# A change to a kernel

A Trainium2 kernel in raw Bass. Each change is traced through the code before it is run; then its result is given, and at the end why.

## The inputs

From the reference program:

~~~python
D_MODEL = 1024
BATCH = 1
SEQ = 512
DEPTH = 2
DEC_BATCH = 1
DEC_SEQ = 64
PAST_LEN = 512
CHUNK = 64
N_A_LAYERS = DEPTH // 2
N_B_LAYERS = DEPTH - N_A_LAYERS
M_HEADS = 8
M_DV = D_MODEL // M_HEADS
M_DK = M_DV // 2
M_IN = 2 * M_HEADS * M_DK + 2 * D_MODEL + 2 * M_HEADS
A_HEADS = 8
A_DH = D_MODEL // (2 * A_HEADS)
N_BUCKETS = 32
MAX_DISTANCE = 128
Q_BLOCK = 128
D_FF = -(-8 * D_MODEL // (3 * 256)) * 256
EPS = 1e-6
NEG_BIG = -1e30
kernel_name = 'yoco_mlstm_diffattn_stream_step'
_drawn_inputs = setup_inputs
def setup_inputs(seed: int = 0) -> dict:
    key = jax.random.key(seed)
    ks = jax.random.split(key, 40)
    def nrm(k, shape, scale):
        return jax.random.normal(k, shape, jnp.float32) * scale
    def gain(k, shape):
        return 1.0 + nrm(k, shape, 0.02)
    fan = D_MODEL ** -0.5
    b_in = nrm(ks[12], (N_A_LAYERS, M_HEADS), 0.1)
    b_f = jnp.linspace(3.0, 6.0, M_HEADS, dtype=jnp.float32)[None, :] + nrm(ks[13], (N_A_LAYERS, M_HEADS), 0.1)
    return {
        'x_prompt': nrm(ks[0], (BATCH, SEQ, D_MODEL), 1.0),
        'x_sample': nrm(ks[1], (DEC_BATCH, DEC_SEQ, D_MODEL), 1.0),
        'c_prompt': nrm(ks[2], (BATCH, D_MODEL), 1.0),
        'c_sample': nrm(ks[3], (DEC_BATCH, D_MODEL), 1.0),
        'state_mlstm_C': nrm(ks[4], (N_A_LAYERS, DEC_BATCH, M_HEADS, M_DK, M_DV), 0.1),
        'state_mlstm_n': nrm(ks[5], (N_A_LAYERS, DEC_BATCH, M_HEADS, M_DK), 0.1),
        'state_mlstm_m': jax.random.uniform(ks[6], (N_A_LAYERS, DEC_BATCH, M_HEADS), jnp.float32, 0.0, 2.0),
        'cache_k': nrm(ks[7], (DEC_BATCH, PAST_LEN, A_HEADS, 2, A_DH), 1.0),
        'cache_v': nrm(ks[8], (DEC_BATCH, PAST_LEN, A_HEADS, 2 * A_DH), 1.0),
        'ada_w': nrm(ks[9], (DEPTH, D_MODEL, 6 * D_MODEL), 0.5 * fan),
        'ada_b': nrm(ks[10], (DEPTH, 6 * D_MODEL), 0.02),
        'norm_g': gain(ks[11], (DEPTH, 2, D_MODEL)),
        'mlstm_w_in': nrm(ks[14], (N_A_LAYERS, D_MODEL, M_IN), fan),
        'mlstm_b_gates': jnp.concatenate([b_in, b_f], axis=-1),
        'mlstm_head_g': gain(ks[15], (N_A_LAYERS, M_HEADS, M_DV)),
        'mlstm_w_out': nrm(ks[16], (N_A_LAYERS, D_MODEL, D_MODEL), fan),
        'kv_norm_g': gain(ks[17], (D_MODEL,)),
        'w_k': nrm(ks[18], (D_MODEL, D_MODEL), fan),
        'w_v': nrm(ks[19], (D_MODEL, D_MODEL), fan),
        'k_norm_g': gain(ks[20], (A_DH,)),
        'attn_w_q': nrm(ks[21], (N_B_LAYERS, D_MODEL, D_MODEL), fan),
        'q_norm_g': gain(ks[22], (N_B_LAYERS, A_DH)),
        'attn_lambda': nrm(ks[23], (N_B_LAYERS, 4, A_DH), 0.1),
        'attn_head_g': gain(ks[24], (N_B_LAYERS, 2 * A_DH)),
        'attn_w_o': nrm(ks[25], (N_B_LAYERS, D_MODEL, D_MODEL), fan),
        'rel_bias': nrm(ks[26], (N_BUCKETS, A_HEADS), 0.5),
        'ffn_w_gate': nrm(ks[27], (DEPTH, D_MODEL, D_FF), fan),
        'ffn_w_up': nrm(ks[28], (DEPTH, D_MODEL, D_FF), fan),
        'ffn_w_down': nrm(ks[29], (DEPTH, D_FF, D_MODEL), D_FF ** -0.5),
    }
def setup_inputs(seed=0):
    import zlib
    import numpy as np
    out = dict(_drawn_inputs(seed))
    spreads = {}
    factors = {'mlstm_head_g': 8.0,
     'kv_norm_g': 2.85,
     'k_norm_g': 2.943,
     'q_norm_g': 8.0,
     'attn_head_g': 99.202,
     'cache_v': 35.438}
    for name, (base, spread) in spreads.items():
        noise = np.random.default_rng([zlib.crc32(name.encode()), seed]).standard_normal(out[name].shape)
        drawn = base * np.exp(spread * noise) if base else spread * noise
        out[name] = __import__('jax').numpy.asarray(drawn.astype(out[name].dtype))
    for name, factor in factors.items():
        out[name] = (out[name] * factor).astype(out[name].dtype)
    return out
~~~

## The kernel

This version passes the check below. Parts that the changes do not touch are left out, as marked.

~~~python
import math
from contextlib import ExitStack
import numpy as np
import concourse.bass as bass
from concourse import mybir
F32 = mybir.dt.float32
F32R = mybir.dt.float32r
ALU = mybir.AluOpType
ACT = mybir.ActivationFunctionType
AX = mybir.AxisListType
P = 128
D = 1024
KT = D // P
TP, TS = 512, 64
T = TP + TS
HT = T // 2
# ... lines 17 to 23 left out
FH = FT // 2
# ... lines 25 to 32 left out
FFN_HALF = 2 * FH + KT
U_AK = U_FFN0 + 2 * FFN_HALF
U_AQ0, U_AV, U_AQ, U_AO = U_AK + 8, U_AK + 10, U_AK + 16, U_AK + 24
U_FFN1 = U_AK + 32
def down_units():
    return [f + hf * FFN_HALF + 2 * FH for f in (U_FFN0, U_FFN1) for hf in range(2)]
# ... lines 39 to 52 left out
A_IN, A_HN, A_FFN0, A_KV, A_Q, A_O, A_FFN1 = range(7)
BUF = [0, 1, 0, 1, 0, 0, 1]
# ... lines 55 to 68 left out
    def wait(self, but=0):
# ... lines 70 to 82 left out
def build(nc, x_in, cond, consts, small, oh_line, table, w_stream, w_down, ada_w, c0n_in, kcache, vcache,
          line_dram, y_out, cp_out, cs_out, m_out, k_out, vp_out, vs_out):
    with ExitStack() as ctx:
        sem = lambda name: ctx.enter_context(nc.semaphore(name))
# ... lines 87 to 190 left out
        def head_part(part, h, c0=0, c1=T):
            return (early_hi, early_lo)[part][h][:, c0:c1] if h < 4 else act[BUF[A_O]][part][:, h, c0:c1]
# ... lines 193 to 205 left out
        evac = [sem(f"evac{s}") for s in range(2)]
# ... lines 207 to 210 left out
        lo_ready = [sem(f"lo_ready{a}") for a in range(7)]
        waited = sem("waited")
        dve_step, act_step, pool_step = sem("dve_step"), sem("act_step"), sem("pool_step")
# ... lines 214 to 239 left out
        y_stored = sem("y_stored")
        mix_sum, mix_hi_ready, mix_lo_ready = sem("mix_sum"), sem("mix_hi_ready"), sem("mix_lo_ready")
        sum_ready, ring_hi, ring_lo, ring_used, last_done, first_kept, block_sum, block_read = (
            sem(n) for n in ("sum_ready", "ring_hi", "ring_lo", "ring_used", "last_done", "first_kept", "block_sum", "block_read"))
# ... lines 244 to 248 left out
        def product_used(eng, hf, g):
# ... lines 250 to 252 left out
            else:
                eng.wait_ge(unit_done, U_FFN1 + hf * FFN_HALF + 2 * FH + 2 * n + 2)
        def ring_free(eng, hf, g):
            if g >= 4:
                product_used(eng, hf, g - 4)
            else:
                eng.wait_ge(unit_done, U_FFN1 + hf * FFN_HALF + 2 * FH - (g < 2))
# ... lines 260 to 288 left out
        def wait_evac(eng, u0, i=0):
            if u0 // 2 > 0:
                eng.wait_ge(evac[u0 % 2], i + u0 // 2)
        def separate(eng):
            eng.sem_inc(waited, 1)
        @block.sync
        def _(sp):
# ... lines 296 to 420 left out
            for h in range(1, H):
                load_unit(U_AQ + 2 + h) if h < H - 2 else load_out(h - (H - 2))
                load_head(h)
                if h == 1:
                    sp.wait_ge(evac[1], (U_AQ + 2) // 2)
# ... lines 426 to 432 left out
            for hf in range(2):
                f, d = U_FFN1 + hf * FFN_HALF, U_FFN1 + hf * FFN_HALF + 2 * FH
# ... lines 435 to 445 left out
        def _(pool):
# ... lines 447 to 478 left out
            for h in range(-1, H):
# ... lines 480 to 483 left out
                if h >= 1:
# ... lines 485 to 487 left out
                    if 2 <= h <= 5:
                        pool.wait_ge(lo_ready[A_O], (0, 0, 1, 1, 3, 4)[h])
# ... lines 490 to 503 left out
            def sum_blocks(hf, n):
                d = U_FFN1 + hf * FFN_HALF + 2 * FH + 2 * n
# ... lines 506 to 523 left out
            for hf in range(2):
                f = U_FFN1 + hf * FFN_HALF
# ... lines 526 to 534 left out
        def _(pe):
            mm = pe.matmul
            def project(u0, i, parts, nk=KT, shift=0, ready=None, bank=None, k0=0, k1=None, weights=None):
                s = u0 % 2
                weights = weights or w_parts[s]
                b = 2 * s if bank is None else bank
                if k0 == 0:
                    pe.wait_ge(lo_split, i * 2 + (u0 + 1))
                    wait_evac(pe, u0, i)
                for k in range(k0, nk if k1 is None else k1):
                    if ready:
                        pe.wait_ge(ready[0], ready[1] + k)
                    for n, (wp, ap) in enumerate(SPLIT3):
                        for half in range(2):
                            n_cols = HT + 2 * (half and shift)
                            last = mm(psum[:, b + half, 0:n_cols], weights[wp][:, k, :],
                                      parts[ap][:, k, half * HT:half * HT + n_cols],
                                      start=(k == 0 and n == 0), stop=(k == nk - 1 and n == 2))
                if k1 is None:
                    last.then_inc(unit_done, 1)
# ... lines 555 to 568 left out
            def project_values(u0, a, tails, ada0=None, between=None, free=None, banks=(range(TT), range(TT))):
                parts = act[BUF[a]]
# ... lines 571 to 609 left out
            def first_step(k):
                if k == 0:
                    pe.wait_ge(line_done, 2)
                for u in range(2):
                    project(u, 0, act[0], ready=(lo_ready[A_IN], 1), k0=k, k1=k + 1 if k < KT - 1 else None)
# ... lines 615 to 629 left out
            project(U_Q + 1, 0, act[0], weights=w_q1)
            modulate(0)
            for p in range(1, 4):
                project(U_Q + 2 * p, 0, act[0])
                project(U_Q + 2 * p + 1, 0, act[0])
# ... lines 635 to 647 left out
            def turn_keys(tt):
# ... lines 649 to 651 left out
                if tt == 0:
                    pe.wait_ge(wexp_ready, 1)
                    pe.wait_ge(evac[0], 5)
                    pe.wait_ge(evac[1], 4)
# ... lines 656 to 706 left out
            for h in range(H):
# ... lines 708 to 710 left out
                if h >= 1:
                    pe.wait_ge(evac[(U_O + h - 1) % 2], (U_O + h - 1) // 2 + 1)
                project(U_O + h, 0, act[0], bank=0, k1=6)
                if h >= 1:
                    core_turn(h - 1)
                project(U_O + h, 0, act[0], bank=0, k0=6)
# ... lines 717 to 719 left out
                    pe.wait_ge(mod_ready, 1)
                if h % 2 == 1:
                    modulate(8 + h // 2)
                core_values(h)
            project(U_OUT, 0, act[1], ready=(lo_ready[A_HN], 1), k1=5)
            core_turn(H - 1)
            project(U_OUT, 0, act[1], ready=(lo_ready[A_HN], 1), k0=5, k1=KT - 1)
            project(U_OUT + 1, 0, act[1], k1=2)
            project(U_OUT, 0, act[1], ready=(lo_ready[A_HN], 1), k0=KT - 1)
            project(U_OUT + 1, 0, act[1], k0=2)
            pe.wait_ge(mod_ready, 2)
            modulate(12)
            for p in range(1, 4):
                project(U_OUT + 2 * p, 0, act[1])
                project(U_OUT + 2 * p + 1, 0, act[1])
                modulate(12 + p)
            def mixed(j, ap, k):
                even, odd = 2 * k, 2 * k + 1
                return (hid[ap][:, even, 0:HT],
                        hid[ap][:, odd, 0:HT],
                        hid[0][:, even, HT:T] if ap else mix_hi[:, 2, k],
                        hid[1][:, even, HT:T] if ap else mix_hi[:, 3, k],
                        (mix_lo if ap else mix_hi)[:, 0, k],
                        (mix_lo if ap else mix_hi)[:, 1, k],
                        hid[ap][:, odd, HT:T])[j]
            def out_pair(hf, n):
                d, tiles = U_FFN1 + hf * FFN_HALF + 2 * FH + 2 * n, FH * (2 + hf)
                b0, b1, b2 = ((4, 5, 6), (7, 0, 1))[n % 2]
                read = 32 * hf + 8 * n
                def product(j, bank, stop=True):
                    g = 7 * n + j
                    pe.wait_ge(ring_lo, 28 * hf + g + 1)
                    for k in range(MK):
                        for i, (wp, ap) in enumerate(SPLIT3):
                            last = mm(psum[:, bank, 0:HT], w_ring[:, (g + 2) % 4, wp, k, :], mixed(j, ap, k),
                                      start=(k == 0 and i == 0), stop=(stop and k == MK - 1 and i == 2))
                    return last
                def last_tile(j, half, bank, start=False):
                    for i, (wp, ap) in enumerate(SPLIT3):
                        last = mm(psum[:, bank, 0:HT], w_last[j][:, wp, :], hid[ap][:, 2 * MK, half * HT:(half + 1) * HT],
                                  start=(start and i == 0), stop=(i == 2))
                    return last
                if n >= 2:
                    pe.wait_ge(block_read, read - 16 + 8)
                elif n == 1:
                    pe.wait_ge(evac[0], (d - 3) // 2 + 1)
                if n == 0:
                    pe.wait_ge(hid_ready, tiles + 2 * MK - 1)
                product(0, b0).then_inc(ring_used, 1)
                if n == 0:
                    pe.wait_ge(hid_ready, tiles + 2 * MK)
                product(1, b1, stop=False).then_inc(ring_used, 1)
                if n == 0:
                    pe.wait_ge(mix_lo_ready, 2 * MK * (hf + 1))
                product(2, b2, stop=False).then_inc(ring_used, 1)
                if n == 0:
                    pe.wait_ge(hid_ready, tiles + FH)
                pe.wait_ge(lo_split, d + 1)
                last_tile(0, 0, b1)
                pe.wait_ge(lo_split, d + 2)
                last_tile(1, 0, b2)
                if n >= 1:
                    pe.wait_ge(block_read, read - 8 + 3)
                last_tile(1, 1, 3, start=True).then_inc(last_done, 1)
                pe.wait_ge(first_kept, 4 * hf + n + 1)
                product(3, b0).then_inc(ring_used, 1)
                pe.wait_ge(block_read, read + 1)
                product(4, b1).then_inc(ring_used, 1)
                pe.wait_ge(block_read, read + 2)
                product(5, b2).then_inc(ring_used, 1)
                pe.wait_ge(block_read, read + 4)
                product(6, b0, stop=False)
                last_tile(0, 1, b0).then_inc(unit_done, 2)
# ... lines 793 to 804 stand in the diff
                    loop(pe, FH - 1, hidden_pair)
                    for n in range(KT // 2):
                        out_pair(hf, n)
            def ffn(u0, a, norm, hid0):
                for hf in range(2):
                    f = u0 + hf * FFN_HALF
                    project(f, 0, act[BUF[a]], shift=1, ready=(lo_ready[a], 2) if hf == 0 else None)
                    if hf == 0:
                        pe.wait_ge(vn_ready, H)
                        norm_sums(norm)
                    project(f + 1, 0, act[BUF[a]], shift=1)
                    if hf == 1:
                        modulate_four(6)
                    def hidden_four(i):
                        for j in range(4):
                            project(f + 2 + j, i * 2, act[BUF[a]], shift=1)
                        modulate_four(7 * hf, i)
                    loop(pe, (FH - 1) // 2, hidden_four)
                    d = f + 2 * FH
                    project(d, 0, hid, nk=FH, ready=(hid_ready, hid0 + FH * hf + 1))
                    project(d + 1, 0, hid, nk=FH)
                    if hf == 0:
                        modulate_four(5)
                    def down_pair(i):
                        project(d + 2, i, hid, nk=FH)
                        project(d + 3, i, hid, nk=FH)
                    loop(pe, KT // 2 - 1, down_pair)
            ffn(U_FFN0, A_FFN0, N_FFN0, 0)
            def head_sums(c0, i=0):
                pe.wait_ge(ksq_ready, i * 2 + (c0 + 1))
                if c0 > 0:
                    pe.wait_ge(ky_ready, i * 2 + c0)
                    pe.wait_ge(kz_ready, i * 2 + c0)
                else:
                    pe.wait_ge(rstd_ready, 3)
                for half in range(2):
                    last = mm(psum[:, 6 + half, 0:HT], cst[:, C_BLK:C_BLK + P], ksq[:, half * HT:(half + 1) * HT],
                              start=True, stop=True)
                last.then_inc(kms_ready, 1)
            def att_scores(g):
                h, qt = divmod(g, 5)
                if qt == 0:
                    pe.wait_ge(stream_in[h % 2], 80 * (h // 2 + 1))
                    pe.wait_ge(k_ready, H + h + 1)
                if g >= 2:
                    pe.wait_ge(scored, g - 1)
                elif g == 0:
                    wait_evac(pe, U_AV + 4)
                else:
                    pe.wait_ge(v_tail, 4)
                b = 2 * ((g + 1) % 2)
                if qt < 4:
                    nk = (qt + 1) * P
                    for c in range(2):
                        r = slice(DK * c, DK * c + DK)
                        last = mm(psum[:, b + c, 0:nk], q_sb[r, h % 2, qt * P:(qt + 1) * P], kt_sb[h][r, 0:nk], start=True, stop=True)
                else:
                    for c in range(2):
                        r = slice(DK * c, DK * c + DK)
                        q = q_sb[r, h % 2, TP:T]
                        mm(psum[r, b, 0:HT], q, kc_sb[h % 2][r, 0:HT], start=True, stop=True)
                        mm(psum[r, b + 1, 0:PAST - HT], q, kc_sb[h % 2][r, HT:PAST], start=True, stop=True)
                        last = mm(psum[r, b + 1, PAST - HT:HT], q, kt_sb[h][r, TP:T], start=True, stop=True)
                last.then_inc(sc_mm, 1)
            project(U_AK, 0, act[1], ready=(lo_ready[A_KV], 1))
            pe.wait_ge(ms_read, 2)
            pe.wait_ge(y0_ready, 2)
            pe.wait_ge(mod_ready, 4)
            norm_sums(N_KV)
            for tt in range(TT):
                t0 = min(tt * P, T - P)
                last = mm(psum[:, 4, tt:tt + 1], tmp[:, 1, t0:t0 + P], cst[:, C_MEAN:C_MEAN + 1], start=True, stop=True)
            last.then_inc(ms_ready, 1)
            project(U_AK + 1, 0, act[1])
            head_sums(0)
            def key_pair(i):
                project(U_AK + 2, i, act[1])
                head_sums(1, i)
                project(U_AK + 3, i, act[1])
                head_sums(2, i)
            loop(pe, 3, key_pair)
            project(U_AQ0, 0, act[0], shift=1, ready=(lo_ready[A_Q], 2))
            head_sums(H - 1)
            project(U_AQ0 + 1, 0, act[0], shift=1)
# ... lines 889 to 981 left out
            def out_part(f):
# ... lines 983 to 985 left out
                if f == 0:
                    pe.wait_ge(evac[(U_AQ + 7) % 2], (U_AQ + 7) // 2 + 1)
                    pe.wait_ge(lo_ready[A_O], 4)
# ... lines 989 to 1052 left out
            for k in range(4):
                pe.wait_ge(lo_ready[A_O], 5 + k)
# ... lines 1055 to 1067 left out
        def _(sa):
# ... lines 1069 to 1082 left out
            def shift_hi(a, c):
                af(act[BUF[a]][0][:, :, T:TW], mod[:, c * KT:(c + 1) * KT, :], ACT.Copy).then_inc(hi_ready[a], 1)
            def scaled_hi(a, scale, m0, i=0):
                m = i * 2 + m0
                for g, c0, c1 in grp:
                    last = af(act[BUF[a]][0][:, m, c0:c1], x[:, m, c0:c1], ACT.Copy, scale=scale(m, g))
# ... lines 1089 to 1094 left out
            for tile, k0, k1 in ((cs_tiles[0], 0, 4), (cs_tiles[1], 4, 7), (cs_tiles[2], 7, 8)):
                af(tile[:, :, 0:2], cs_in[:, k0:k1, :], ACT.Silu).then_inc(silu_ready, 1)
# ... lines 1097 to 1112 left out
            af(as2(row(R_F)), psum[32:32 + H, 0:2, 0:HT], ACT.Identity,
               bias=sml[32:32 + H, S_BG:S_BG + 1]).then_inc(evac[0], 1)
# ... lines 1115 to 1119 left out
            for m in range(8):
                u = U_Q + m
                sa.wait_ge(unit_done, u + 1)
                af(as2(qk[:, m, :]), halves(2 * (u % 2)), ACT.Copy, scale=1.0 if m < 4 else DK ** -0.5).then_inc(evac[u % 2], 1)
# ... lines 1124 to 1133 left out
            def mixer_values(nh):
                sa.wait_ge(unit_done, U_V + 4 * nh + 4)
                for tt in (0, 1, 4) if nh == 0 else (4, 0, 1):
# ... lines 1137 to 1139 left out
                    if tt == 1:
                        last.then_inc(evac[0], 2)
# ... lines 1142 to 1176 left out
            for h in range(H + 1):
# ... lines 1178 to 1188 left out
                if h < H:
                    u = U_O + h
                    sa.wait_ge(unit_done, u + 1)
                    af(as2(sg[:, h % 2, :]), halves(0), ACT.Sigmoid).then_inc(evac[u % 2], 1)
# ... lines 1193 to 1202 left out
            def feed(u0, norm, feeds, ready=None):
                def pair(i):
                    for j in range(2):
                        if ready:
                            sa.wait_ge(ready, i * 2 + (j + 1))
                        else:
                            sa.wait_ge(evac[(u0 + j) % 2], i + ((u0 + j) // 2 + 1))
# ... lines 1210 to 1215 left out
            def hidden(c0, u0):
                def tile(i, first=False):
                    sa.wait_ge(evac[1], i + (u0 // 2 + 1))
# ... lines 1219 to 1228 left out
            def ring_part(hf, g):
                n, j = divmod(g, 7)
                d, name = U_FFN1 + hf * FFN_HALF + 2 * FH + 2 * n, PRODUCTS[j]
# ... lines 1232 to 1238 left out
            def hidden_mixed(hf):
                c0, u0 = FH * (2 + hf), U_FFN1 + hf * FFN_HALF
                def tile(i, odd, between=()):
                    sa.wait_ge(evac[1], i + (u0 // 2 + 1))
# ... lines 1243 to 1261 left out
                for g in range(7 * (KT // 2)):
                    n, j = divmod(g, 7)
                    if j == 0:
# ... lines 1265 to 1267 left out
                        else:
                            sa.wait_ge(block_read, 32 * hf + 8 * n - 4)
# ... lines 1270 to 1274 left out
            feed(U_OUT, N_FFN0, [(A_FFN0, gain_of(1))])
            norm_guess(N_FFN0)
            hidden(0, U_FFN0)
            sa.wait_ge(unit_done, U_FFN0 + FFN_HALF)
            hidden(FH, U_FFN0 + FFN_HALF)
            sa.wait_ge(mod_ready, 4)
            shift_hi(A_Q, LAYER)
            feed(U_FFN0 + FFN_HALF + 2 * FH, N_KV, [(A_KV, kv_gain), (A_Q, gain_of(2))])
            def kq_square(c, u):
                s = u % 2
                kq = kf[:, c % 2, :]
                sa.wait_ge(evac[s], u // 2 + 1)
# ... lines 1287 to 1304 left out
            def att_values_out(nh):
                sa.wait_ge(unit_done, U_AV + 4 * nh + 4)
                for tt in (0, 1, 4):
# ... lines 1308 to 1310 left out
                    if tt == 1:
                        last.then_inc(evac[0], 2)
# ... lines 1313 to 1350 left out
                    sa.wait_ge(ov_ready, h)
                af(tmp[:, 5, TP:T], psum[:, 4, 448:512], ACT.Copy)
            def out_prompt(h):
                af(tmp[:, 5, 0:TP], psum[:, 5, :], ACT.Copy).then_inc(o_out, 1)
                sa.wait_ge(o_out, h + 1)
                if h >= 1:
                    sa.wait_ge(oms_ready, h)
                af(tmp[:, 0, :], tmp[:, 5, :], ACT.Square).then_inc(osq_ready, 1)
            def z_sample(h):
                sa.wait_ge(oms_ready, h + 1)
                if h >= 1:
                    sa.wait_ge(ov_ready, h)
                af(tmp[:, 1, TP:T], psum[:, 4, 448:512], ACT.Identity, bias=EPSC, scale=D / P)
            def z_prompt(h):
                af(tmp[:, 1, 0:TP], psum[:, 6, :], ACT.Identity, bias=EPSC, scale=D / P).then_inc(oz_ready, 1)
            def head_guess(h):
                sa.wait_ge(oz_ready, h + 1)
                steps(af(tmp[:, 2, :], tmp[:, 1, :], ACT.Ln))
                steps.wait()
                af(tmp[:, 2, :], tmp[:, 2, :], ACT.Exp, scale=-0.5).then_inc(oy_ready, 1)
            def head_hi(h):
                if h == 0:
                    sa.wait_ge(kv_stored, 192)
                elif h == 1:
                    sa.wait_ge(av_done, 20)
                elif h == 4:
                    sa.wait_ge(unit_done, U_AO)
                sa.wait_ge(ov_ready, h + 1)
                af(head_part(0, h), o_place[h][:, :], ACT.Copy, scale=ahg).then_inc(hi_ready[A_O], 1)
            sa.preload_act_table_set("natural_log_exp_and_others")
            hi_at = {(2, 2): 0, (4, 3): 1, (4, 4): 2, (5, 2): 3, (6, 2): 4, (7, 2): 5}
            for g in range(5 * H):
                p, s = divmod(g, 5)
                queries, out = 1 <= p < H - 1, p >= 1
                if g >= 2:
                    att_by_key(g - 2)
                late = p >= H - 2
                if s == 1 and queries and not late:
                    query_z(p + 1)
                elif s == 2 and out:
                    out_sample(p - 1)
                elif s == 3 and out and not late:
                    z_sample(p - 1)
                att_exp(g)
                if s == 1 and queries and late:
                    query_z(p + 1)
                elif s == 3 and late:
                    z_sample(p - 1)
                if s == 0 and p >= 1 and queries:
                    kq_square(H + p + 1, U_AQ + p + 1)
                elif s == 1 and queries:
                    query_guess(p + 1)
                elif s == 2 and out:
                    out_prompt(p - 1)
                elif s == 3 and out:
                    z_prompt(p - 1)
                elif s == 4 and out:
                    head_guess(p - 1)
                if (p, s) in hi_at:
                    head_hi(hi_at[p, s])
            att_by_key(5 * H - 2)
            att_by_key(5 * H - 1)
            out_sample(H - 1)
            out_prompt(H - 1)
            head_hi(H - 2)
            z_sample(H - 1)
            z_prompt(H - 1)
            head_guess(H - 1)
            head_hi(H - 1)
            shift_hi(A_FFN1, LAYER + SH_B)
            feed(U_AO, N_FFN1, [(A_FFN1, gain_of(3))], ready=o_x)
            norm_guess(N_FFN1)
            sa.wait_ge(kv_stored, 192)
            hidden_mixed(0)
            sa.wait_ge(unit_done, U_FFN1 + FFN_HALF)
            hidden_mixed(1)
            d = U_FFN1 + FFN_HALF + 2 * FH
            for m in range(KT):
                sa.wait_ge(evac[(d + m) % 2], (d + m) // 2 + 1)
                sa.dma_start(y_out[:, m], x[:, m, :]).then_inc(y_stored, 16)
            sa.wait_ge(m_stored, 16)
            sa.wait_ge(state_stored, 128)
            sa.wait_ge(y_stored, 16 * KT)
        @block.vector
        def _(ve):
            steps = Steps(ve, dve_step)
            grp = ((0, 0, TP), (1, TP, T))
            parts3 = ((0, 0, HT, 0), (1, 0, PH, 0), (1, PH, HT, 1))
            tt_, ts_, stt = ve.tensor_tensor, ve.tensor_scalar, ve.scalar_tensor_tensor
            def set_gain(n, c):
                return stt(out=gain[:, n], in0=mod[:, 8 * c:8 * c + 8, :], scalar=1.0,
                           in1=sml[:, S_NG + 16 * n:S_NG + 16 * n + 16].rearrange("p (m g) -> p m g", g=2),
                           op0=ALU.add, op1=ALU.mult)
            def modulation(n0, n1, done, norm=None):
                p, units = (n0 - ADA_START) // 2, n1 - n0
                cols = rstd[:, 0:32 * units]
                ve.wait_ge(ada_mv, p + units // 2)
                steps(ve.transpose(cols, pair_rows(p, units // 2)))
                steps.wait()
                last = tt_(mod[:, n0:n1, :], by_unit(cols)[:, :, 0:2],
                           sml[:, S_ADAB + 2 * n0:S_ADAB + 2 * n1].rearrange("p (m g) -> p m g", g=2), ALU.add)
                if norm:
                    steps(last)
                    steps.wait()
                    last = set_gain(*norm)
                last.then_inc(mod_ready, 1)
                ve.wait_ge(mod_ready, done)
            def modulation_four(q, i=0):
                ve.wait_ge(quad_mv, i + (q + 1))
                ve.transpose(quad_cols, quad_rows).then_inc(quad_free, 1)
                ve.wait_ge(quad_free, i + (q + 2))
                n0 = ADA_QUADS + 4 * q
                tt_(mod[:, bass.ds(i * 4 + n0, 4), :], by_unit(quad_cols)[:, :, 0:2],
                    sml[:, bass.ds(i * 8 + (S_ADAB + 2 * n0), 8)].rearrange("p (m g) -> p m g", g=2), ALU.add).then_inc(quad_mod, 1)
            def newton(y, z, t, out):
                steps(tt_(t, y, y, ALU.mult))
                steps.wait()
                steps(stt(out=t, in0=t, scalar=-0.5, in1=z, op0=ALU.mult, op1=ALU.mult))
                steps.wait()
                return stt(out=out, in0=t, scalar=1.5, in1=y, op0=ALU.add, op1=ALU.mult)
            def norm_rstd(n):
                ve.wait_ge(ms_ready, n + 1 + (n > N_KV))
                ts_(as2(tmp[:, 2, :]), halves(6), EPS, None, ALU.add).then_inc(ms_read, 1)
                ve.wait_ge(ms_read, n + 1 + (n > N_KV))
                ve.wait_ge(y0_ready, n + 1 + (n > N_KV))
                newton(rstd[:, :], tmp[:, 2, :], tmp[:, 3, :], rstd[:, :]).then_inc(rstd_ready, 1)
                ve.wait_ge(rstd_ready, n + 1)
            def acc_clear(sums=0):
                if sums:
                    ve.wait_ge(ms_ready, sums)
                steps(ve.memset(tmp[:, 1, :], 0.0))
                steps.wait()
            def acc_tile(n, m0, i=0):
                ve.wait_ge(sq_ready, i * 2 + (8 * n + m0 + 1))
                if 8 * n + m0 > 0:
                    ve.wait_ge(acc_done, i * 2 + (8 * n + m0))
                sq = tmp[:, (0, 3, 4)[m0 % 3] if n == N_IN else 0, :]
                tt_(tmp[:, 1, :], tmp[:, 1, :], sq, ALU.add).then_inc(acc_done, 1)
            def shift_lo(a, c):
                ve.wait_ge(hi_ready[a], 1)
                tt_(act[BUF[a]][1][:, :, T:TW], mod[:, 8 * c:8 * c + 8, :], act[BUF[a]][0][:, :, T:TW].bitcast(F32),
                    ALU.subtract).then_inc(lo_ready[a], 1)
            def scaled_lo(a, scale, m0, i=0):
                m = i * 2 + m0
                ve.wait_ge(hi_ready[a], i * 2 + (m0 + 1 + SHIFT[a]))
                for g, c0, c1 in grp:
                    last = stt(out=act[BUF[a]][1][:, m, c0:c1], in0=x[:, m, c0:c1], scalar=scale(m, g),
                               in1=act[BUF[a]][0][:, m, c0:c1].bitcast(F32), op0=ALU.mult, op1=ALU.subtract)
                last.then_inc(lo_ready[a], 1)
            gain_of = lambda n: (lambda m, g: gain[:, n, m, g:g + 1])
            kv_gains = sml[:, S_KVG:S_KVG + 16].rearrange("p (m g) -> p m g", g=2)
            kv_gain = lambda m, g: kv_gains[:, m, g:g + 1]
            def residual(u0, c, norm=None, feeds=()):
                def pair(i):
                    for j in range(2):
                        s, m = (u0 + j) % 2, i * 2 + j
                        ve.wait_ge(unit_done, i * 2 + (u0 + j + 1))
                        for half, a0, a1, g in parts3:
# ... lines 1509 to 1511 left out
                        last.then_inc(evac[s], 1)
                        if feeds:
                            ve.wait_ge(evac[s], i + ((u0 + j) // 2 + 1))
# ... lines 1515 to 1519 left out
            def hidden(c0, u0, q0=None):
                def tile(i, first=False):
# ... lines 1522 to 1525 left out
                    tt_(as2(tmp[:, 2, :]), halves(2), as2(rstd[:, :]), ALU.mult).then_inc(evac[1], 1)
# ... lines 1527 to 1530 left out
                    tt_(as2(tmp[:, 3, :]), halves(0), as2(rstd[:, :]), ALU.mult).then_inc(evac[0], 1)
                    ve.wait_ge(evac[0], i + ((u0 + 1) // 2 + 1))
# ... lines 1533 to 1572 left out
            def first_lo(m):
                ve.wait_ge(hi_ready[A_IN], m + 1)
                tt_(act[0][1][:, m, 0:T], xr[:, m, :], act[0][0][:, m, 0:T].bitcast(F32), ALU.subtract).then_inc(lo_ready[A_IN], 1)
# ... lines 1576 to 1589 left out
            ve.wait_ge(evac[0], 1)
# ... lines 1591 to 1610 left out
            def mixer_values(nh):
# ... lines 1612 to 1614 left out
                last.then_inc(evac[1], 2)
# ... lines 1616 to 1715 left out
            def core_gate(h):
                u = U_O + h
                ve.wait_ge(turned, h + 1)
                ve.wait_ge(evac[u % 2], u // 2 + 1)
# ... lines 1720 to 1723 left out
            def gated_lo(h):
                ve.wait_ge(vn_ready, h + 1)
                ve.wait_ge(hi_ready[A_HN], h + 1)
                tt_(act[1][1][:, h, 0:T], hv[:, :], act[1][0][:, h, 0:T].bitcast(F32), ALU.subtract).then_inc(lo_ready[A_HN], 1)
# ... lines 1728 to 1739 left out
            ve.wait_ge(lo_ready[A_HN], H)
# ... lines 1741 to 1745 left out
            ve.sem_inc(quad_free, 1)
# ... lines 1747 to 1751 left out
            hidden(FH, U_FFN0 + FFN_HALF, q0=7)
# ... lines 1753 to 1758 left out
            residual(U_FFN0 + FFN_HALF + 2 * FH, GATE_B, N_KV, [(A_KV, kv_gain), (A_Q, gain_of(2))])
            def kq_raw(c, u):
# ... lines 1761 to 1766 left out
                tt_(as2(kf[:, c % 2, :]), halves(2 * s), as2(rstd[:, :]), ALU.mult).then_inc(evac[s], 1)
# ... lines 1768 to 1824 left out
            for nh in range(2):
# ... lines 1826 to 1830 left out
                last.then_inc(evac[1], 2)
# ... lines 1832 to 1836 left out
            def query_second(n):
# ... lines 1838 to 1840 left out
                tt_(kf[:, n % 2, HT:T], psum[:, 7, 0:HT], rstd[:, HT:T], ALU.mult).then_inc(evac[u % 2], 1)
# ... lines 1842 to 1868 left out
            def head_lo(h):
                ve.wait_ge(hi_ready[A_O], h + 1)
                stt(out=head_part(1, h), in0=o_place[h][:, :], scalar=ahg, in1=head_part(0, h).bitcast(F32),
                    op0=ALU.mult, op1=ALU.subtract).then_inc(lo_ready[A_O], 1)
# ... lines 1873 to 1885 left out
            def out_residual():
                for m in range(KT + 1):
                    if m < KT:
# ... lines 1889 to 1898 left out
                        if m in (4, 5):
                            ve.wait_ge(o_x, m + 1)
                            ve.sem_inc(evac[m - 4], 4)
                    if m > 0:
                        ve.wait_ge(o_x, m)
                        scaled_lo(A_FFN1, gain_of(3), m - 1)
# ... lines 1905 to 1939 left out
            shift_lo(A_FFN1, LAYER + SH_B)
# ... lines 1941 to 1943 left out
            def ring_rest(hf, g):
                n, j = divmod(g, 7)
                d, w = U_FFN1 + hf * FFN_HALF + 2 * FH + 2 * n, w_ring[:, (g + 2) % 4]
                ve.wait_ge(ring_hi, 28 * hf + g + 1)
                tt_(w[:, 1], w_block(d, PRODUCTS[j]), w[:, 0].bitcast(F32), ALU.subtract).then_inc(ring_lo, 1)
            def hidden_mixed(hf):
                c0, u0 = FH * (2 + hf), U_FFN1 + hf * FFN_HALF
                even, odd = as2(tmp[:, 1, :]), as2(tmp[:, 5, :])
                def tile(i, is_odd, gate_parts=(), up_parts=(), sums=None):
# ... lines 1953 to 1955 left out
                    ve.tensor_copy(shift_sb[:, 0, :], psum[:, 3, HT:HT + 2])
                    tt_(as2(tmp[:, 2, :]), halves(2), as2(rstd[:, :]), ALU.mult).then_inc(evac[1], 1)
                    for g in gate_parts:
                        ring_rest(hf, g)
                    ve.wait_ge(unit_done, i * 2 + (u0 + 2))
                    ve.wait_ge(hid_ready, i + c0)
                    ve.tensor_copy(shift_sb[:, 1, :], psum[:, 1, HT:HT + 2])
                    tt_(as2(tmp[:, 3, :]), halves(0), as2(rstd[:, :]), ALU.mult).then_inc(evac[0], 1)
                    ve.wait_ge(evac[0], i + ((u0 + 1) // 2 + 1))
                    ve.wait_ge(sg_ready, i + (c0 + 1))
                    for g, a0, a1 in grp:
                        last = stt(out=h[:, a0:a1], in0=tmp[:, 3, a0:a1], scalar=shift_sb[:, 1, g:g + 1],
                                   in1=tmp[:, 4, a0:a1], op0=ALU.add, op1=ALU.mult)
                    last.then_inc(hf_ready, 1)
                    ve.wait_ge(hf_ready, i + (c0 + 1))
                    if sums:
                        sums()
                    for g in up_parts:
                        ring_rest(hf, g)
                    ve.wait_ge(hhi_ready, i + (c0 + 1))
                    tt_(hid[1][:, i, :], h, hid[0][:, i, :].bitcast(F32), ALU.subtract).then_inc(hid_ready, 1)
                def two_tiles(i, gate_parts=(), up_parts=()):
                    done = lambda n: i * 2 + (2 * MK * hf + n)
                    summed = lambda n: i * 3 + (3 * MK * hf + n)
                    def first_sums():
                        mix = as2(tmp[:, 0, :])
                        tt_(mix[:, 0], even[:, 1], even[:, 0], ALU.subtract)
                        tt_(mix[:, 1], odd[:, 1], even[:, 1], ALU.subtract).then_inc(mix_sum, 1)
                    tile(i * 2 + 1, True, sums=first_sums)
                    ve.wait_ge(mix_sum, summed(1))
                    tt_(even[:, 1], as2(tmp[:, 0, :])[:, 1], even[:, 0], ALU.add).then_inc(mix_sum, 1)
                    ve.wait_ge(mix_sum, summed(2))
                    tt_(even[:, 0], odd[:, 0], even[:, 1], ALU.subtract).then_inc(mix_sum, 1)
                    ve.wait_ge(mix_hi_ready, done(1))
                    tt_(mix_lo[:, 0:2, i, :], as2(tmp[:, 0, :]), mix_hi[:, 0:2, i, :].bitcast(F32), ALU.subtract).then_inc(mix_lo_ready, 1)
                    ve.wait_ge(mix_hi_ready, done(2))
                    tt_(hid_both[:, :, i * 2, HT:T], even, mix_hi[:, 2:4, i, :].bitcast(F32), ALU.subtract).then_inc(mix_lo_ready, 1)
                    ve.wait_ge(mix_lo_ready, done(2))
                    tile(i * 2 + 2, False, gate_parts, up_parts)
                tile(0, False)
                loop(ve, MK - 1, two_tiles)
                two_tiles(MK - 1, (0, 1), (2,))
                ring_rest(hf, 3)
            def residual_pairs(hf):
                d0 = U_FFN1 + hf * FFN_HALF + 2 * FH
                first, own, third = (tmp[:, r, c * HT:(c + 1) * HT] for r, c in ((0, 0), (0, 1), (1, 0)))
                def to_x(m, half, src, inc=None):
                    for h, a0, a1, g in parts3:
                        if h == half:
                            xs = x[:, m, half * HT + a0:half * HT + a1]
                            last = stt(out=xs, in0=src[:, a0:a1], scalar=mod[:, 8 * (LAYER + GATE_B) + m, g:g + 1], in1=xs,
                                       op0=ALU.mult, op1=ALU.add)
                            if inc is None or (half == 1 and g == 0):
                                steps(last)
                    if inc is not None:
                        last.then_inc(inc, 1)
                def add(dst, a, b):
                    tt_(dst, a, b, ALU.add).then_inc(block_sum, 1)
                    sums[0] += 1
                    ve.wait_ge(block_sum, sums[0])
                sums = [16 * hf]
                for g in range(7 * (KT // 2)):
                    n, j = divmod(g, 7)
                    m = 2 * n
                    b0, b1, b2 = (psum[:, b, 0:HT] for b in ((4, 5, 6), (7, 0, 1))[n % 2])
                    if j > 0:
                        product_used(ve, hf, g)
                    if j == 2:
                        ve.wait_ge(last_done, 4 * hf + n + 1)
                        ve.wait_ge(first_kept, 4 * hf + n + 1)
                        add(b1, b1, first)
                        to_x(m, 0, b1, block_read)
# ... lines 2028 to 2033 stand in the diff
                        tt_(own, b0, first, ALU.add).then_inc(block_read, 1)
                        ve.wait_ge(block_read, 32 * hf + 8 * n + 4)
                    elif j == 4:
                        add(third, b1, own)
                    elif j == 5:
                        tt_(own, b2, own, ALU.add).then_inc(block_read, 1)
                        ve.wait_ge(block_read, 32 * hf + 8 * n + 5)
                        add(b1, b1, own)
                        steps.wait()
                        to_x(m + 1, 1, b1, block_read)
                        ve.wait_ge(block_read, 32 * hf + 8 * n + 2)
                        to_x(m + 1, 0, own, block_read)
                    elif j == 6:
# ... lines 2047 to 2053 stand in the diff
            for hf in range(2):
                hidden_mixed(hf)
                residual_pairs(hf)
def _buckets():
    rel = np.arange(LINE) - 575
    nb, exact, far = 16, 8, 128
    n = np.abs(rel)
    large = exact + (np.log(np.maximum(n, 1).astype(np.float32) / np.float32(exact)) / np.float32(math.log(far / exact))
                     * np.float32(nb - exact)).astype(np.int32)
    return np.where(rel > 0, nb, 0) + np.where(n < exact, n, np.minimum(large, nb - 1))
def _constants():
    c = np.zeros((P, NCONST), np.float32)
    c[:, C_ID:C_ID + P] = np.eye(P)
    c[:, C_MEAN:C_MEAN + P] = 1.0 / D
    c[:, C_BLK:C_BLK + P] = np.kron(np.eye(2), np.ones((64, 64))) / 64
    c[:, C_HEAD:C_HEAD + P] = 1.0 / P
    c[:, C_OHC:C_OHC + 64] = np.eye(8).reshape(1, 64)
    c[:, C_CAUSAL:C_CAUSAL + P] = np.where(np.arange(P)[:, None] > np.arange(P)[None, :], NEG, 0.0)
    c[:, C_SEL2:C_SEL2 + 64] = np.tile(np.eye(64), (2, 1))
    c[:, C_ONE:] = 1.0
    line = (np.arange(32)[:, None] == _buckets()[None, :]).astype(np.float32)
    return c, line
def _by_tile(w):
    k, m = w.shape[0] // P, w.shape[1] // P
    return w.reshape(k, P, m, P).transpose(2, 1, 0, 3).reshape(m, P, k * P)
def _by_rows(w):
    return w.reshape(4, 2, P, 2, 512).transpose(3, 0, 2, 1, 4).reshape(8, P, 1024)
def _columns(v):
    return v.reshape(-1, P).T
def _small(i):
    s = np.zeros((P, NSMALL), np.float32)
    s[:, S_NG:S_NG + 64] = np.repeat(_columns(i["norm_g"].reshape(-1)), 2, axis=1)
    s[:, S_KVG:S_KVG + 16] = np.repeat(_columns(i["kv_norm_g"]), 2, axis=1)
    s[:, S_MHG:S_MHG + 8] = i["mlstm_head_g"][0].T
    s[:, S_KG] = np.tile(i["k_norm_g"], 2)
    s[:, S_QG] = np.tile(i["q_norm_g"][0], 2)
    s[:, S_AHG] = i["attn_head_g"][0]
    s[0:8, S_BG] = i["mlstm_b_gates"][0, 0:8]
    s[32:40, S_BG] = i["mlstm_b_gates"][0, 8:16]
    s[0:8, S_M0] = i["state_mlstm_m"][0, 0]
    s[:, S_LAM:S_LAM + 256] = i["attn_lambda"][0].reshape(1, 256)
    s[:, S_ADAB:] = np.repeat(_columns(i["ada_b"].reshape(-1)), 2, axis=1)
    return s
def _arrays(i):
    w_in = i["mlstm_w_in"][0]
    gates = np.zeros((D, P), np.float32)
    gates[:, 0:8] = w_in[:, 3072:3080]
    gates[:, 32:40] = w_in[:, 3080:3088]
    stream = [_by_tile(gates), _by_tile(w_in[:, 0:1024]), _by_rows(w_in[:, 1024:2048]), _by_tile(w_in[:, 2048:3072]),
              _by_tile(i["mlstm_w_out"][0])]
    down = []
    for l in range(2):
        gate, up = _by_tile(i["ffn_w_gate"][l]), _by_tile(i["ffn_w_up"][l])
        stream.append(np.stack([gate, up], axis=1).reshape(2 * FT, P, D))
        if l == 0:
            stream += [_by_tile(i["w_k"]), _by_rows(i["w_v"]), _by_tile(i["attn_w_q"][0]), _by_tile(i["attn_w_o"][0])]
        for hf in range(2):
            down.append(_by_tile(i["ffn_w_down"][l][hf * FH * P:(hf + 1) * FH * P]))
    consts, line = _constants()
    x = np.concatenate([i["x_prompt"][0], i["x_sample"][0]], axis=0)
    return {
        "x": x.T.reshape(KT, P, T).transpose(1, 0, 2),
        "cond": np.stack([_columns(i["c_prompt"][0]), _columns(i["c_sample"][0])], axis=2),
        "consts": consts,
        "small": _small(i),
        "oh_line": line,
        "table": i["rel_bias"],
        "w_stream": np.concatenate(stream),
        "w_down": np.concatenate(down),
        "ada_w": np.concatenate([_by_tile(i["ada_w"][l]) for l in range(2)]),
        "c0n": np.concatenate([i["state_mlstm_C"][0, 0], i["state_mlstm_n"][0, 0][:, :, None]], axis=2).transpose(1, 0, 2),
        "kcache": i["cache_k"][0].transpose(1, 2, 3, 0).reshape(H, P, PAST),
        "vcache": i["cache_v"][0].reshape(4, P, H, P).transpose(2, 1, 0, 3).reshape(H, P, 4 * P),
# ... lines 2127 to 2147 left out
~~~

## The check

Each version is built for the chip and then run in the instruction-level simulator with its race detector on. The run must end, and the outputs must be finite and agree with the reference within bounds. A version can fail by a data race, a semaphore race, a deadlock, NaN or inf, wrong values, a read of memory that it has not written, or a refusal by the build. The simulator fills memory that was never written with NaN and refuses most reads of bytes that still belong to an earlier tile.

## Change 1, to the kernel above

~~~diff
--- before.py
+++ after.py
@@ -793,12 +793,18 @@
             def ffn_last():
                 for hf in range(2):
                     f = U_FFN1 + hf * FFN_HALF
-                    project(f, 0, act[BUF[A_FFN1]], shift=1, ready=(lo_ready[A_FFN1], 2) if hf == 0 else None)
+                    feed, ready = act[BUF[A_FFN1]], (lo_ready[A_FFN1], 2)
                     if hf == 0:
+                        project(f, 0, feed, shift=1, ready=ready, k1=KT - 1)
+                        project(f + 1, 0, feed, shift=1, k1=4)
+                        project(f, 0, feed, shift=1, ready=ready, k0=KT - 1)
                         pe.wait_ge(oz_ready, H)
                         pe.wait_ge(oy_ready, H)
                         norm_sums(N_FFN1)
-                    project(f + 1, 0, act[BUF[A_FFN1]], shift=1)
+                        project(f + 1, 0, feed, shift=1, k0=4)
+                    else:
+                        project(f, 0, feed, shift=1)
+                        project(f + 1, 0, feed, shift=1)
                     def hidden_pair(i):
                         project(f + 2, i, act[BUF[A_FFN1]], shift=1)
                         project(f + 3, i, act[BUF[A_FFN1]], shift=1)
@@ -2028,6 +2034,8 @@
                         steps.wait()
                         to_x(m + 1, 0, b2, block_read)
                         to_x(m + 1, 1, psum[:, 3, 0:HT], block_read)
+                        ve.wait_ge(block_read, 32 * hf + 8 * n + 3)
+                        ve.sem_inc(evac[(d0 + m) % 2], 1)
                     elif j == 3:
                         if n > 0:
                             ve.wait_ge(evac[(d0 + m - 1) % 2], (d0 + m - 1) // 2 + 1)
@@ -2047,7 +2055,6 @@
                         add(b0, b0, third)
                         to_x(m, 1, b0, block_read)
                         ve.wait_ge(block_read, 32 * hf + 8 * n + 8)
-                        ve.sem_inc(evac[(d0 + m) % 2], 1)
                         ve.sem_inc(evac[(d0 + m + 1) % 2], 1)
                     if g + 4 < 7 * (KT // 2):
                         ring_rest(hf, g + 4)
~~~

### Trace

1. The diff, hunk by hunk.
 - PE, `ffn_last`: for `hf == 0`, units `f` and `f + 1` are split by k and interleaved (banks 2,3 and 0,1; `lo_ready[A_FFN1]`, `lo_split`, `evac`, `unit_done`). For `hf == 1` the calls are the old ones, with a local name `feed`.
 - DVE, `residual_pairs`, j == 2: adds a wait on `block_read` at 32hf+8n+3 and `ve.sem_inc(evac[(d0 + m) % 2], 1)`.
 - DVE, j == 6: removes that same increment and keeps the one for `m + 1`.

2. Does the split `project` keep its waits? The first call has k 0..6 and waits `lo_ready` up to 2+6 = 8. `project(f + 1, ..., k1=4)` reads tiles 0..3, which need at most 5, already met. The resumed call waits 2+7 = 9 before tile 7, and `f + 1` from k0=4 follows it. Since 1 comes from `shift_lo` and 8 from `scaled_lo`, 9 is reachable. Closed.

3. Do the accumulation groups clash? `f` is odd, because `hidden` waits on `evac[1]` for `u0`. It therefore writes banks 2,3 while `f + 1` writes 0,1. `start` is given at k == 0, n == 0 only, and `stop` at k == 7. The Trainium skill's PSUM page says `first_mm` clears only its own bank and the quadrants written, so the open groups do not disturb each other. Only the calls with `k1` None increment `unit_done`, in order f then f+1. Closed.

4. Can the earlier `wait_evac(f + 1)` block the producers? It needs `evac[0]` at (f+1)//2, whose last four increments come from `ve.sem_inc(evac[m - 4], 4)` at m == 4, guarded by `o_x`. Those come from the output units, before this one. The weight slot 0 was released by unit f-1. No cycle shows in the printed lines.

5. Count `block_read` inside one n. At j == 2 three `to_x` calls give +1, +2, +3; j == 3 gives +4; j == 5 gives +5, then +6 and +7; j == 6 gives +8. The new wait at +3 thus means that b1, b2 and bank 3 have been read. For hf = 0, n = 3, that permits PE to begin the next half's `f` in banks 2,3. Bank 3's last reader is the third `to_x`, so this PSUM reuse is ordered. Banks 0,1 are guarded by `evac[0]`, still incremented at the end.

6. Are other `evac` readers affected? d0 = U_FFN1 + hf*FFN_HALF + 2FH is odd, so m even gives `evac[1]` and m + 1 gives `evac[0]`. PE's `evac[0]` wait at n == 1 and DVE's wait at j == 3, `evac[(d0 + m - 1) % 2]`, both take the unchanged semaphore. The totals stay equal.

7. What else does `evac[1]` promise? At the end ACT runs
 `sa.wait_ge(evac[(d + m) % 2], (d + m) // 2 + 1)` and then
 `sa.dma_start(y_out[:, m], x[:, m, :])`.
 The DMA reads both halves of tile m. Even tile m receives half 0 at j == 2 (`to_x(m, 0, b1, block_read)`), but half 1 at j == 6 (`to_x(m, 1, b0, block_read)`). The increment now stands between them.

8. Could something else hold ACT back? Take hf = 1, n = 3, m = 6. ACT leaves `hidden_mixed(1)` after ring part 27, whose slot needs product 23, that is n = 3, j == 2. No use of product 27 is needed. The y loop then passes m = 5 on `evac[0]` from n = 2. For m = 6 it needs the `evac[1]` increment given at n = 3, j == 2. The DMA of `x[:, 6, :]` may then start, while DVE still has j = 3, 4, 5 and 6 to do before writing `x[:, 6, HT:T]`. The +8 wait and the odd increment come after that write and order only m = 7.

9. Does tile 7's wait cover it? It follows the DMA for m = 6 on ACT, so it gives no order to that read. Tile 6 half 1 is read by the DMA and written by DVE with nothing between. The overlap is likely in real timing too, since four products remain, each awaited by DVE. Tile 4 is exposed in the same way to a lesser degree.

10. Weighing: the PE interleave and the PSUM reuse close. The unordered access to `x[:, m, HT:T]` exists on every run for m = 6. It would also store an incomplete sum, but the detector should flag the SBUF conflict before outputs are compared. The forecast is a data race between the output DMA and the last `to_x`.

Verdict before the run: it fails with a data race (chance of passing: 4 in 100).

### Result

The version failed with a data race.

~~~text
RaceCondition: Single-core race (core 0)
READ(x_49) without proper synchronization with prior op WRITE(x_49) which is DVE instruction #1498, but this READ is only synchronized with DVE instructions through #1496. The current op is SDMA packets on HWDGE queue of Activation (qActDynamicHW) engines 0,1,2,3,4,5,6,7,8,9,10,11,12,13,14,15 (#14 on engine 0).
Prior Instruction I-13752 : DVE TensorScalarPtr wait:S[block_sum]>=28 out=[dt.float32@x_49_set+2592:[[4608, 128], [1, 224]]] in=[dt.float32@psum_set+2048:[[4096, 128], [1, 224]], dt.float32@mod_58_set+184:[[192, 128], [1, 1]], dt.float32@x_49_set+2592:[[4608, 128], [1, 224]]] op0=AluOpType.mult reverse0=False op1=AluOpType.add reverse1=False apply_transpose=False is_tensor_scalar_addr=False is_scalar_tensor_tensor=True is_tensor_tensor_scan=False negate_second_output=False  update:S[dve_step]++1
Current Instruction I-10763 : ACT DMACopy wait:S[evac1]>=91 out=[dt.float32@out_y_set+2304:[[4608, 128], [1, 576]]] in=[dt.float32@x_49_set+2304:[[4608, 128], [1, 576]]] queue=qActDynamicHW mode=Copy oob_is_err=True cce_op=AluOpType.bypass single_packet=False ant_dge_precooked=True  update:S[y_stored]+=16
~~~

## Trying a fix

Steps 7 and 9 found it. Offset 2304 is tile 4; the write at +2592 under `block_sum` >= 28 is n = 2, j == 6. `evac1` >= 91 precedes it. ACT's store must await each pair's last `block_read`; moving the increment back would undo the early release.

~~~diff
--- before.py
+++ after.py
@@ -1434,4 +1434,5 @@
             for m in range(KT):
                 sa.wait_ge(evac[(d + m) % 2], (d + m) // 2 + 1)
+                sa.wait_ge(block_read, 40 + 8 * (m // 2))
                 sa.dma_start(y_out[:, m], x[:, m, :]).then_inc(y_stored, 16)
             sa.wait_ge(m_stored, 16)
~~~

For hf = 1 the last `to_x` of pair n brings `block_read` to 32 + 8n + 8, which is the new count, so both halves of an even tile are written before its store. The last count is 64, the semaphore's total, and all ring parts on ACT precede the loop, so no deadlock is expected. All increments come in DVE order. A remaining risk is a wrong value from the interleaved groups, which the race could have hidden; steps 2 and 3 hold against it. Chance of passing: 93 in 100.

The patched version passed the check.

The run bears out the cause and the counts 40 to 64; the patched version was not run on a chip. The patch cures the fault. For odd tiles the new wait adds nothing, since their `evac[0]` increment already follows count 8n + 8 of the half. Half 0 of an even tile is complete sooner but still waits for half 1, as before the change. Both the PE interleave and the early increment are kept, though neither was run alone.

## Why change 1 failed

The semaphore waits ahead of a DMA must cover every write by another engine to the bytes that it reads, as the code and the message show. Before the change the even increment stood after the wait for `32 * hf + 8 * n + 8`, so `evac` protected the store. A chip is exposed too: the Trainium skill's DMA page says that the issuing sequencer waits and DMA engines do not, so `y_out` could receive half 1 without its last sum.

The trace in hindsight. Steps 5 and 7 decided it: `block_read` +3 against the half 1 write that gives +8, with the increment between them and a DMA reading the whole tile.

Steps 8 to 10 worked the case on m = 6, while the message names tile 4, which step 9 mentioned only as exposed to a lesser degree. Tile 4 is open because `ring_rest` for part 23 is issued at g = 19, so product 23 need not follow the write at g = 20. The tile 6 race and the stored incomplete sum were not seen in a run. Step 8 rested partly on the left-out body of `product_used`.

The patched version keeps the PE interleave and the early increment and passes, which settles the doubts of steps 2 to 6 for the simulator.

To carry over. When a semaphore increment is moved earlier, list every waiter on that semaphore, on every engine. For a store that uses it as "tile finished", check that each write to the bytes it copies is still complete before the increment, as the wait on `block_read` ahead of `ve.sem_inc` ensures here, or that another wait before the store covers that write.
